# A change to a kernel

A Trainium2 kernel in Tile for eight cores. Each change is traced through the code before it is run; then its result is given, and at the end why.

## The inputs

From the reference program:

~~~python
D_MODEL = 1024
BATCH = 1
SEQ = 1024
DEPTH = 1
N_MIXERS = 3
MEM_LEN = 256
EPS = 1e-6
A_HEADS = 4
A_DQK = D_MODEL // 8
A_DV = D_MODEL // A_HEADS
A_CHUNK = 64
A_CONV = 4
A_IN = 2 * A_HEADS * A_DQK + 2 * A_HEADS * A_DV + 2 * A_HEADS
B_HEADS = 4
B_DK = D_MODEL // 8
B_DV = D_MODEL // B_HEADS
B_RANK = 16
B_TAU = 16.0
B_CHUNK = 32
B_IN = 2 * B_HEADS * B_DK + 2 * B_HEADS * B_DV + B_RANK
C_GROUP = 16
C_GROUPS = D_MODEL // C_GROUP
C_STATE = 64
DT_MIN = 1e-3
DT_MAX = 1e-1
X_HEADS = 4
X_DH = D_MODEL // X_HEADS
D_FF = ((8 * D_MODEL + 3 * 256 - 1) // (3 * 256)) * 256
kernel_name = 'hybrid_mlstm_gla_s5_xattn_swiglu'
F32 = jnp.float32
~~~

The reference program's inputs, by name, type and shape, before any split over the cores:

~~~text
x: bfloat16 [1, 1024, 1024]
mem: bfloat16 [1, 256, 1024]
norm_mix: bfloat16 [1, 1024]
norm_x: bfloat16 [1, 1024]
norm_ffn: bfloat16 [1, 1024]
norm_mem: bfloat16 [1024]
norm_final: bfloat16 [1024]
a_w_in: bfloat16 [1, 1024, 3080]
a_conv_w: bfloat16 [1, 4, 1024]
a_gate_b: bfloat16 [1, 8]
a_norm: bfloat16 [1, 1024]
a_w_out: bfloat16 [1, 1024, 1024]
b_w_in: bfloat16 [0, 1024, 3088]
b_gate_w2: bfloat16 [0, 16, 512]
b_gate_b: bfloat16 [0, 512]
b_norm: bfloat16 [0, 1024]
b_w_out: bfloat16 [0, 1024, 1024]
c_w_in: bfloat16 [0, 1024, 1024]
c_lam_re: bfloat16 [0, 64, 64]
c_lam_im: bfloat16 [0, 64, 64]
c_log_dt: bfloat16 [0, 64]
c_b_re: bfloat16 [0, 64, 64, 16]
c_b_im: bfloat16 [0, 64, 64, 16]
c_c_re: bfloat16 [0, 64, 16, 64]
c_c_im: bfloat16 [0, 64, 16, 64]
c_d: bfloat16 [0, 1024]
c_w_gate: bfloat16 [0, 1024, 1024]
c_b_gate: bfloat16 [0, 1024]
c_w_out: bfloat16 [0, 1024, 1024]
x_w_q: bfloat16 [1, 1024, 1024]
x_w_kv: bfloat16 [1, 1024, 2048]
x_w_o: bfloat16 [1, 1024, 1024]
f_w_gate: bfloat16 [1, 1024, 2816]
f_w_up: bfloat16 [1, 1024, 2816]
f_w_down: bfloat16 [1, 2816, 1024]
~~~

## The kernel

This version passes the check below. Parts that the changes do not touch are left out, as marked.

~~~python
import concourse.bass as bass
from concourse import mybir
from concourse.libnrt import PhysicalAddress, get_dma_mask_from_physical, logical_to_physical_core_id
from concourse.masks import make_identity
BF = mybir.dt.bfloat16
F32 = mybir.dt.float32
F16 = mybir.dt.float16
ACT = mybir.ActivationFunctionType
ALU = mybir.AluOpType
ENG = mybir.EngineType
# ... lines 11 to 17 stand in the diff
        "mem": (None, "hbm", None),
# ... lines 19 to 47 stand in the diff
    with ExitStack() as es:
        _body(tc, ins, outs, es)
def _body(tc, ins, outs, es):
    nc = tc.nc
    v, s, g, pe, sp = nc.vector, nc.scalar, nc.gpsimd, nc.tensor, nc.sync
    pid = nc.partition_id()
    head = pid // 2
    half = pid % 2
    x = ins["x"]
    w_in = ins["a_w_in"][0]
    con = es.enter_context(tc.sbuf_pool(name="con", bufs=1))
    ar = es.enter_context(tc.sbuf_pool(name="ar", bufs=1))
    ps = es.enter_context(tc.psum_pool(name="ps", bufs=4))
    es.enter_context(tc.manual_schedule(engines={ENG.PE, ENG.Activation, ENG.DVE, ENG.SP, ENG.Pool}))
    KB = 1024
    def A(kb, shape, dt, name):
        return ar.tile(shape, dt, name=name, offset=int(round(kb * KB)))
    def mm(shape, name, dt=F32):
        return ps.tile(shape, dt, name=name, tag="mm", bufs=4)
    def tr(shape, name, dt=F16):
        return ps.tile(shape, dt, name=name, tag="tr", bufs=2)
    def one(shape, name, tag, dt=F32):
        return ps.tile(shape, dt, name=name, tag=tag, bufs=1)
    def dep(inst, on):
        tc.add_manual_dep(inst.ins, on.ins.name, mybir.DependencyInfo(mybir.DependencyClass.Sync, mybir.DependencyReason.DATA))
    chain = []
    def load(out, in_, after=None, window=3):
        i = sp.dma_start(out=out, in_=in_)
        if window and len(chain) >= window:
            dep(i, chain[-window])
        if after is not None:
            dep(i, after)
        chain.append(i)
        return i
    xt = [A(2 * c, [128, 1024], BF, f"x{c}") for c in range(4)]
    wqk = A(8, [128, 8, 256], BF, "wqk")
    wk = A(12, [128, 8, 256], BF, "wk")
    wq = A(16, [128, 8, 256], BF, "wq")
    wqT = A(20, [128, 2, 1024], BF, "wqT")
    memt = A(24, [128, 1024], BF, "memt")
    memT = A(26, [128, 8, 128], F16, "memT")
    wv = A(28, [128, 8, 256], BF, "wv")
    wo = A(32, [128, 2, 1024], BF, "wo")
    wvo = A(36, [128, 8, 512], BF, "wvo")
    z = A(44, [128, 2, 520], F16, "z")
    kT = A(46.5, [128, 2, 128], F16, "kT")
    vT = A(47, [128, 2, 128], BF, "vT")
    xT = A(48, [128, 8, 516], F16, "xT")
    xhn = A(56.5, [3, 1024], F16, "xhn")
    mub = A(60, [128, 512], F32, "mub")
    mb = A(62, [128, 512], F32, "mb")
    mbm = A(64, [128, 4, 128], F32, "mbm")
    qd = A(66, [128, 512], F32, "qd")
    dd = [A(o, [128, 512 - 128 * i], F32, f"d{i}") for i, o in enumerate((68, 70, 120, 121))]
    qkT = A(72, [128, 2, 512], F16, "qkT")
    sg = A(74, [128, 4, 256], F32, "sg")
    vx = A(78, [128, 4, 258], F16, "vx")
    pts = [A(80.25 + 1 * c, [128, 512 - 128 * c], F16, f"p{c}") for c in range(3)] + [A(83.25, [128, 128], F16, "p3")]
    str_ = A(84, [128, 8, 264], F16, "str")
    kw = A(88.25, [128, 4, 128], F16, "kw")
    hs = A(89.25, [128, 8, 2, 64], F16, "hs")
    qb = A(91.25, [128, 512], F16, "qb")
    yb = [A(92.25 + 0.5 * i, [128, 256], F16, f"y{i}") for i in range(4)]
    st = A(94.25, [128, 264], F16, "st")
    c0 = A(94.8125, [128, 264], F16, "c0")
# ... lines 113 to 128 stand in the diff
    hb1 = A(L + 40, [128, 1024], F16, "hb1")
# ... lines 130 to 147 stand in the diff
    for i in range(2):
        s.dma_start(out=vecA[8 + 4 * i:12 + 4 * i, :], in_=ins["a_conv_w"][0][:, bass.ds(head * 128 + 512 * i, 128)])
    wg8 = con.tile([128, 8, 8], BF, name="wg8")
    for c in range(4):
        load(xt[c][:], x[0, bass.ds(half * 512 + c * 128, 128), :], window=0)
    load(xh[:], x[0, bass.ds(half * 509, 3), :], window=0)
    load(wg8[:], kp(w_in[:, 3072:3080]), window=0)
    load(wqk[:, :, 128:256], kp(w_in[:, bass.ds(512 + head * 128, 128)]), window=0)
    load(wqk[:, :, 0:128], kp(w_in[:, bass.ds(head * 128, 128)]), window=0)
    load(wvo[:, :, 0:256], kp(w_in[:, bass.ds(1024 + head * 256, 256)]))
    load(memt[:], ins["mem"][0])
    load(wk[:], kp(ins["x_w_kv"][0][:, bass.ds(head * 256, 256)]))
    load(wq[:], kp(ins["x_w_q"][0]))
    load(wvo[:, :, 256:512], kp(w_in[:, bass.ds(2048 + head * 256, 256)]))
    load(wv[:], kp(ins["x_w_kv"][0][:, bass.ds(1024 + head * 256, 256)]))
    load(wo[:], kp(ins["x_w_o"][0]))
    idf = con.tile([128, 128], F32, name="idf")
    make_identity(nc, idf[:])
    ident = con.tile([128, 128], BF, name="ident")
    v.tensor_copy(ident[:], idf[:])
    idh = con.tile([128, 128], F16, name="idh")
    v.tensor_copy(idh[:], idf[:])
    ones = con.tile([128, 128], F32, name="ones")
    g.memset(ones[:], 1.0)
    tri = con.tile([128, 128], F32, name="tri")
    g.affine_select(out=tri[:], in_=ones[:], compare_op=ALU.is_ge, fill=0.0, base=0, pattern=[[1, 128]], channel_multiplier=-1)
    bigm = con.tile([128, 128], F32, name="bigm")
    g.memset(bigm[:], -BIG)
    g.affine_select(out=bigm[:], in_=bigm[:], compare_op=ALU.is_ge, fill=BIG, base=0,
                    pattern=[[1, 128]], channel_multiplier=-1)
    sel = con.tile([128, 4, 128], F32, name="sel")
    v.tensor_copy(sel[:], idf[:, 0:4].unsqueeze(2).broadcast_to([128, 4, 128]))
    rT = con.tile([128, 128], F32, name="rT")
    v.memset(rT[:], 0.0)
    Ml = con.tile([128, 128], F32, name="Ml")
    v.memset(Ml[:], 0.0)
    two = con.tile([128, 2], F32, name="two")
    g.memset(two[:, 0:1], 0.0)
    g.memset(two[:, 1:2], 1.0)
    epsc = con.tile([128, 1], F32, name="epsc")
    g.memset(epsc[:], EPS)
    hf = con.tile([128, 1], F32, name="hf")
    v.tensor_copy(hf[:], two[:, bass.ds(half, 1)])
    lfp = con.tile([128, 5], F32, name="lfp")
    g.memset(lfp[:, 0:1], 0.0)
    msg = con.tile([128, 4], F32, name="msg")
    g.memset(msg[:], 0.0)
    g.memset(vx[:, :, 256:258], 1.0)
    g.memset(st[:, 256:264], 0.0)
    gb = con.tile([128, 8], BF, name="gb")
    g.dma_start(out=gb[:], in_=ins["a_gate_b"][0:1, :].broadcast_to([128, 8]))
    vecB = con.tile([26, 128], BF, name="vecB")
    g.dma_start(out=vecB[0:8, :], in_=ins["norm_mem"].rearrange("(k p) -> k p", p=128))
    g.dma_start(out=vecB[8:16, :], in_=ins["norm_x"][0].rearrange("(k p) -> k p", p=128))
    g.dma_start(out=vecB[16:24, :], in_=ins["norm_ffn"][0].rearrange("(k p) -> k p", p=128))
    g.dma_start(out=vecB[24:26, :], in_=ins["a_norm"][0].rearrange("(k p) -> k p", p=128))
    s.preload_act_table_set("natural_log_exp_and_others")
    wz = con.tile([128, 512], BF, name="wz")
    v.memset(wz[:], 0.0)
    def warm_pe(n):
        p = mm([128, 512], "pwz")
        for _ in range(n):
            pe.matmul(p[:], wz[:, 0:128], wz[:], start=True, stop=True)
    def rstd(r, ss, n=1024.0):
        s.activation(r, ss, ACT.Ln, scale=1.0 / n, bias=epsc[0:r.shape[0], :])
        s.activation(r, r, ACT.Exp, scale=-0.5)
    def sumsq(eng, src, out, n=128):
        if eng == "s":
            s.activation(junks[0:n, 0:src.shape[-1]], src, ACT.Square, accum_out=out)
        else:
            v.scalar_tensor_tensor(out=junkv[0:n, 0:src.shape[-1]], in0=src, scalar=1.0, in1=src, op0=ALU.mult, op1=ALU.mult, accum_out=out)
    ssx = con.tile([128, 5], F32, name="ssx")
    rx = con.tile([128, 5], F32, name="rx")
    v.memset(ssx[:], 1.0)
    warm_pe(10)
    pga = tr([128, 16], "pga", BF)
    pe.transpose(pga[:], vecA[:], ident[0:16, 0:16])
    ga = con.tile([128, 16], F32, name="ga")
    v.tensor_copy(ga[:], pga[:])
    gmix = ga[:, 0:8]
    for m in range(8):
        g.tensor_scalar(out=dg[:, m, :], in0=ident[:], scalar1=ga[:, 8 + m:9 + m], scalar2=None, op0=ALU.mult)
# ... lines 230 to 232 left out
    for k in range(8):
        pt = (mm if k % 2 else tr)([128, 512], f"ptr{k}", BF)
        for c in range(4):
            pe.transpose(pt[:, c * 128:(c + 1) * 128], xt[c][:, k * 128:(k + 1) * 128], ident[:])
        if k in (1, 4, 6):
            s.activation(xT[:, k, 4:516], pt[:], ACT.Copy, scale=gmix[:, k:k + 1])
        else:
            v.tensor_scalar(out=xT[:, k, 4:516], in0=pt[:], scalar1=gmix[:, k:k + 1], scalar2=None, op0=ALU.mult)
    sumsq("s", xt[3][:], ssx[:, 3:4])
    sumsq("v", xh[:], ssx[0:3, 4:5], n=3)
    rstd(rx[:], ssx[:])
    pk = mm([128, 512], "pk")
    for k in range(8):
        pe.matmul(pk[:], wqk[:, k, 128:256], xT[:, k, 4:516], start=(k == 0), stop=(k == 7))
    pg = one([128, 4, 8], "pg", "b0")
# ... lines 248 to 250 left out
    prT = tr([4, 128], "prT", F32)
    pe.transpose(prT[:], rx[:, 0:4], idf[:])
    v.tensor_copy(rT[0:4, :], prT[:])
    v.tensor_scalar(out=xhn[:], in0=xh[:], scalar1=rx[0:3, 4:5], scalar2=None, op0=ALU.mult)
    gt = con.tile([128, 4, 8], F32, name="gt")
    v.tensor_tensor(out=gt[:], in0=pg[:], in1=rx[:, 0:4].unsqueeze(2).broadcast_to([128, 4, 8]), op=ALU.mult)
    v.tensor_tensor(out=gt[:], in0=gt[:], in1=gb[:].unsqueeze(1).broadcast_to([128, 4, 8]), op=ALU.add)
# ... lines 258 to 262 left out
    v.scalar_tensor_tensor(out=ng[:], in0=fg, scalar=-1.0, in1=fg, op0=ALU.mult, op1=ALU.min)
    v.tensor_copy(ig[:], gt[:, :, bass.ds(head, 1)])
    ig = ig[:, :, 0]
    s.activation(ng[:], ng[:], ACT.Exp)
    s.activation(ng[:], ng[:], ACT.Ln, bias=1.0)
    pq = mm([128, 512], "pq")
    def qproj(ks):
        for k in ks:
            pe.matmul(pq[:], wqk[:, k, 0:128], xT[:, k, 4:516], start=(k == 0), stop=(k == 7))
    qproj(range(0, 2))
    prb = mm([128, 512], "prb")
    for c in range(4):
        pe.matmul(prb[:, c * 128:(c + 1) * 128], sel[:, c, :], rT[:], start=True, stop=True)
    s.copy(rb[:], prb[:])
    pth = tr([128, 8, 4], "pth", F16)
    for k in range(8):
        pe.transpose(pth[:, k, 0:3], xhn[:, k * 128:(k + 1) * 128], idh[0:3, 0:3])
    v.tensor_tensor(out=xT[:, :, 1:4], in0=pth[:, :, 0:3], in1=gmix.unsqueeze(2).broadcast_to([128, 8, 3]), op=ALU.mult)
    lf = con.tile([128, 4], F32, name="lf")
    v.scalar_tensor_tensor(out=lf[:], in0=fg, scalar=0.0, in1=ng[:], op0=ALU.min, op1=ALU.subtract)
    v.tensor_tensor_scan(out=lfp[:, 1:5], data0=ones[:, 0:4], data1=lf[:], initial=0.0, op0=ALU.mult, op1=ALU.add)
    v.tensor_tensor(out=z[:, 1, 4:516], in0=pk[:], in1=rb[:], op=ALU.mult)
    rxh = con.tile([128, 4], F32, name="rxh")
    v.tensor_scalar(out=rxh[:], in0=rx[:, 0:4], scalar1=0.5, scalar2=None, op0=ALU.mult)
    qproj(range(2, 5))
    ph = one([128, 2, 4], "ph", "b1")
    for i in (1, 0):
        for k in range(8):
            pe.matmul(ph[:, i, 0:3], wqk[:, k, i * 128:(i + 1) * 128], xT[:, k, 1:4], start=(k == 0), stop=(k == 7))
    v.tensor_scalar(out=z[:, :, 1:4], in0=ph[:, :, 0:3], scalar1=hf[:], scalar2=None, op0=ALU.mult)
    pF = tr([128, 8], "pF", F32)
    pe.matmul(pF[:, 0:5], ones[:], lfp[:], start=True, stop=False)
    pe.matmul(pF[:, 0:4], tri[:], lf[:], start=False, stop=True)
    u = con.tile([128, 4], F32, name="u")
    v.tensor_tensor(out=u[:], in0=ig, in1=pF[:, 0:4], op=ALU.subtract)
    Fc = con.tile([128, 5], F32, name="Fc")
    v.tensor_copy(Fc[:], pF[:, 0:5])
    qproj(range(5, 8))
    ssm = con.tile([128, 1], F32, name="ssm")
    rm = con.tile([128, 1], F32, name="rm")
    sumsq("s", memt[:], ssm[:])
    rstd(rm[:], ssm[:])
    def conv_mm(i):
        p = mm([128, 512], f"pc{i}")
        for j in range(4):
            pe.matmul(p[:], dg[:, 4 * i + j, :], z[:, i, 1 + j:513 + j], start=(j == 0), stop=(j == 3))
        s.activation(ee[i][:], p[:], ACT.Tanh, scale=0.5)
        return p
    def conv_act(i, p):
        v.scalar_tensor_tensor(out=qkT[:, i, :], in0=ee[i][:], scalar=1.0, in1=p[:], op0=ALU.add, op1=ALU.mult)
    def vproj(c2):
        p = mm([128, 2, 256], f"pv{c2}")
        for c in (2 * c2, 2 * c2 + 1):
            for k in range(8):
                pe.matmul(p[:, c % 2, :], xT[:, k, 4 + c * 128:132 + c * 128], wvo[:, k, 0:256], start=(k == 0), stop=(k == 7))
        for c in (2 * c2, 2 * c2 + 1):
            s.activation(vx[:, c, 0:256], p[:, c % 2, :], ACT.Copy, scale=rx[:, c:c + 1])
    def oproj(c2, which):
        p = mm([128, 2, 256], f"po{c2}{which[0]}")
        for c in which:
            for k in range(8):
                pe.matmul(p[:, c, :], xT[:, k, 4 + (2 * c2 + c) * 128:132 + (2 * c2 + c) * 128], wvo[:, k, 256:512], start=(k == 0), stop=(k == 7))
        for c in which:
            s.activation(sg[:, 2 * c2 + c, :], p[:, c, :], ACT.Tanh, scale=rxh[:, 2 * c2 + c:2 * c2 + c + 1])
    pc1 = conv_mm(1)
    puT = tr([4, 128], "puT", F32)
    pe.transpose(puT[:], u[:], idf[:])
    v.tensor_tensor_scan(out=Ml[0:4, :], data0=ones[0:4, :], data1=puT[:], initial=-1e30, op0=ALU.mult, op1=ALU.max)
    v.tensor_tensor(out=z[:, 0, 4:516], in0=pq[:], in1=rb[:], op=ALU.mult)
    pgb = tr([128, 26], "pgb", BF)
    pe.transpose(pgb[:], vecB[:], ident[0:26, 0:26])
    conv_act(1, pc1)
    gn = con.tile([128, 26], F32, name="gn")
    v.tensor_copy(gn[:], pgb[:])
    gmem, gffn = gn[:, 0:8], gn[:, 16:24]
    pmb = one([128, 512], "pmb", "b0")
    for c in range(4):
        pe.matmul(pmb[:, c * 128:(c + 1) * 128], sel[:, c, :], Ml[:], start=True, stop=True)
    pmt = tr([128, 4], "pmt", F32)
    pe.transpose(pmt[:], Ml[0:4, :], idf[0:4, 0:4])
    vproj(0)
    v.tensor_copy(mub[:, 0:128], pmb[:, 0:128])
    for c in range(1, 4):
        v.tensor_scalar(out=mub[:, c * 128:(c + 1) * 128], in0=pmb[:, c * 128:(c + 1) * 128], scalar1=mub[:, c * 128 - 1:c * 128], scalar2=None, op0=ALU.max)
    nme = con.tile([128, 1], F32, name="nme")
    v.tensor_scalar(out=nme[:], in0=mub[:, 511:512], scalar1=0.0, scalar2=-1.0, op0=ALU.max, op1=ALU.mult)
    v.tensor_tensor(out=msg[:, 0:1], in0=Fc[:, 4:5], in1=nme[:], op=ALU.subtract)
    rec = con.tile([128, 8, 4], F32, name="rec")
    _broadcast(tc, rec, rec[:], msg[:], "R p f -> S p R f", "repeat")
    ws = con.tile([128, 4], F32, name="ws")
    s.activation(ws[:], u[:], ACT.Exp, bias=nme[:])
    muc = con.tile([128, 4], F32, name="muc")
    v.tensor_copy(muc[:, 0:1], pmt[:, 0:1])
    v.tensor_tensor(out=muc[:, 1:4], in0=pmt[:, 1:4], in1=mub[:].rearrange("p (c t) -> p c t", c=4)[:, 0:3, 127], op=ALU.max)
    ptk = tr([128, 512], "ptk", F16)
    for c in range(4):
        pe.transpose(ptk[:, c * 128:(c + 1) * 128], qkT[:, 1, c * 128:(c + 1) * 128], idh[:])
    for c in range(4):
        v.tensor_scalar(out=kw[:, c, :], in0=ptk[:, c * 128:(c + 1) * 128], scalar1=ws[:, c:c + 1], scalar2=None, op0=ALU.mult)
    vproj(1)
    SC = 0.25 * 128.0 ** -0.5
    pc0 = conv_mm(0)
    memn = memt[:].bitcast(F16)
    v.tensor_scalar(out=memn, in0=memt[:], scalar1=rm[:], scalar2=None, op0=ALU.mult)
    pst = one([128, 512], "pst", "b1")
    for c in range(4):
# ... lines 369 to 375 stand in the diff
        pw = tr([128, 1024], f"pw{e}", BF)
        for k in range(8):
            pe.transpose(pw[:, k * 128:(k + 1) * 128], wq[:, k, e * 128:(e + 1) * 128], ident[:])
        s.copy(wqT[:, e, :], pw[:])
    src = head * 2
    m0 = con.tile([128, 1], F32, name="m0")
    v.tensor_tensor(out=memT[:], in0=pmm[:], in1=gmem.unsqueeze(2).broadcast_to([128, 8, 128]), op=ALU.mult)
    conv_act(0, pc0)
    v.tensor_tensor(out=m0[:], in0=rec[:, bass.ds(src, 1), 0], in1=hf[:], op=ALU.mult)
    v.tensor_scalar(out=mb[:], in0=mub[:], scalar1=m0[:], scalar2=None, op0=ALU.max)
    enm = con.tile([128, 4], F32, name="enm")
    v.scalar_tensor_tensor(out=enm[:], in0=muc[:], scalar=m0[:], in1=Fc[:, 0:4], op0=ALU.max, op1=ALU.add)
    gxs = con.tile([128, 8], F32, name="gxs")
    v.tensor_scalar(out=gxs[:], in0=gn[:, 8:16], scalar1=1.0 / 16, scalar2=None, op0=ALU.mult)
    gan = con.tile([128, 2], F32, name="gan")
    v.tensor_scalar(out=gan[:], in0=gn[:, 24:26], scalar1=0.5, scalar2=None, op0=ALU.mult)
    def decay(c):
        n = 512 - c * 128
        if c < 3:
            s.activation(dd[c][:, 128:n], mb[:, (c + 1) * 128:512], ACT.Exp, scale=-1.0, bias=u[:, c:c + 1])
        s.activation(dd[c][:, 0:128], mbm[:, c, :], ACT.Exp, scale=-1.0, bias=u[:, c:c + 1])
# ... lines 397 to 441 stand in the diff
    for j in range(4):
        for c in range(j + 1):
            pe.matmul(pn[j][:, 0:257], pts[c][:, (j - c) * 128:(j - c + 1) * 128], vx[:, c, 0:257], start=(c == 0), stop=False)
        pe.matmul(pn[j][:, 0:257], qb[:, j * 128:(j + 1) * 128], c0[:, 0:257], start=False, stop=True)
        v.scalar_tensor_tensor(out=sg[:, j, :], in0=sg[:, j, :], scalar=1.0, in1=pn[j][:, 0:256], op0=ALU.add, op1=ALU.mult)
        v.tensor_copy(dn[:, j:j + 1], pn[j][:, 256:257])
        s.activation(junks[:, 0:256], pn[j][:, 0:256], ACT.Square, accum_out=ssh[:, j:j + 1])
    pvm = one([128, 2, 128], "pvm", "b0")
# ... lines 450 to 455 stand in the diff
    v.scalar_tensor_tensor(out=dn[:], in0=dn[:], scalar=256.0 * EPS, in1=dn[:], op0=ALU.mult, op1=ALU.mult)
    v.tensor_tensor(out=ssh[:], in0=ssh[:], in1=dn[:], op=ALU.add)
    v.tensor_copy(vT[:], pvm[:])
    ch = con.tile([128, 4], F32, name="ch")
    s.activation(ch[:], ssh[:], ACT.Ln, scale=1.0 / 256)
    s.activation(ch[:], ch[:], ACT.Exp, scale=-0.5)
    py = [tr([128, 512], f"py{k}", F16) for k in range(2)]
    for j in range(4):
        if j == 1:
            s.activation(yb[j][:], sg[:, j, :], ACT.Copy, scale=ch[:, j:j + 1])
        else:
            v.tensor_scalar(out=yb[j][:], in0=sg[:, j, :], scalar1=ch[:, j:j + 1], scalar2=None, op0=ALU.mult)
        for k in range(2):
            pe.transpose(py[k][:, j * 128:(j + 1) * 128], yb[j][:, k * 128:(k + 1) * 128], idh[:])
# ... lines 470 to 475 stand in the diff
            pe.matmul(pvl[:], vT[:, e, :], wo[:, e, n * 512:(n + 1) * 512], start=(e == 0), stop=(e == 1))
        (s.copy if n else v.tensor_copy)(vl[:, n * 512:(n + 1) * 512], pvl[:])
    _broadcast(tc, va, va[:], vl[:], "R p f -> S p R f", "repeat")
    warm_pe(7)
    for k in range(8):
        load(wout[:, k, :], ins["a_w_out"][0][k * 128:(k + 1) * 128, :])
# ... lines 482 to 495 stand in the diff
    ss1 = con.tile([128, 2], F32, name="ss1")
    def wo_mm(n, ks):
        for k in ks:
            hh = k // 2
            pe.matmul(po[n][:], ha[:, k % 2, 2 * hh:2 * hh + 2, :], wout[:, k, hv[n]], start=(k == 0), stop=(k == 7))
    def to_ptb(dst, src_t, n, idt):
        for k in range(4):
            pe.transpose(dst[n][:, k, :], src_t[:, (4 * n + k) * 128:(4 * n + k + 1) * 128], idt[:])
    wo_mm(0, range(8))
    v.tensor_tensor(out=hb1[:, hv[0]], in0=po[0][:], in1=xres[:, hv[0]], op=ALU.add)
    sumsq("s", hb1[:, hv[0]], ss1[:, 0:1])
    wo_mm(1, range(6))
    to_ptb(ptb, hb1, 0, idh)
    s.copy(hT1[:, 0:4, :], ptb[0][:])
    wo_mm(1, range(6, 8))
    v.tensor_tensor(out=hb1[:, hv[1]], in0=po[1][:], in1=xres[:, hv[1]], op=ALU.add)
    sumsq("s", hb1[:, hv[1]], ss1[:, 1:2])
    r1 = con.tile([128, 1], F32, name="r1")
    mx = con.tile([128, 4], F32, name="mx")
    sm = con.tile([128, 4], F32, name="sm")
# ... lines 516 to 522 stand in the diff
    to_ptb(ptb, hb1, 1, idh)
# ... lines 524 to 533 stand in the diff
        one_ = slice(hh, hh + 1)
        v.tensor_reduce(out=mx[:, one_], in_=psc[hh][:], axis=mybir.AxisListType.X, op=ALU.max)
        v.tensor_scalar(out=mx[:, one_], in0=mx[:, one_], scalar1=r1[:], scalar2=-1.0, op0=ALU.mult, op1=ALU.mult)
        s.activation(pr[:, hh, :], psc[hh][:], ACT.Exp, scale=r1[:], bias=mx[:, one_], accum_out=sm[:, one_])
    def normalise(hh):
        one_ = slice(hh, hh + 1)
        v.reciprocal(sm[:, one_], sm[:, one_])
        v.tensor_scalar(out=pr[:, hh, :], in0=pr[:, hh, :], scalar1=sm[:, one_], scalar2=None, op0=ALU.mult)
    def to_pT(b):
# ... lines 543 to 630 stand in the diff
        v.tensor_tensor(out=h3[:, hv[n]], in0=pd[n][:], in1=h2[:, hv[n]], op=ALU.add)
        sumsq("s", h3[:, hv[n]], ss3[:, n:n + 1])
    g.tensor_tensor(out=hg[:, hv[0]], in0=h3[:, hv[0]], in1=gfin[:, hv[0]], op=ALU.mult)
    v.tensor_tensor(out=hg[:, hv[1]], in0=h3[:, hv[1]], in1=gfin[:, hv[1]], op=ALU.mult)
    v.tensor_tensor(out=r3[:], in0=ss3[:, 0:1], in1=ss3[:, 1:2], op=ALU.add)
# ... lines 636 to 648 stand in the diff
~~~

## The check

Each version is built for the chip and then run in the instruction-level simulator with its race detector on. The run must end, and the outputs must be finite and agree with the reference within bounds. A version can fail by a data race, a semaphore race, a deadlock, NaN or inf, wrong values, a read of memory that it has not written, or a refusal by the build. The simulator fills memory that was never written with NaN and refuses most reads of bytes that still belong to an earlier tile. Tile gives a tile its slot at its first write; tiles of one tag take their slots in the order in which the code first writes them, while other ready work may be reordered; a deadlock over slots is found when the kernel is built.

## Change 1, to the kernel above

~~~diff
--- before.py
+++ after.py
@@ -11,7 +11,9 @@
 GROUPS = [list(range(8))]
 EPS = 1e-6
 BIG = 3.0e38
-NCH = 11
+WIDTHS = (256, 256, 256, 256, 256, 128)
+NCH = len(WIDTHS)
+PAIRS = [[0, 1], [2, 3], [4, 5], [6, 7]]
 def input_shard_spec():
     head = ("core_a", "core_b")
     return {
@@ -19,29 +21,43 @@
         "x_w_q": (None, None, head),
         "x_w_o": (None, head, None),
         "a_norm": (None, head),
+        "f_w_gate": (None, None, "hbm"),
+        "f_w_up": (None, None, "hbm"),
+        "f_w_down": (None, "hbm", None),
     }
 def _broadcast(tc, out_tile, out_ap, in_ap, pattern, mode):
     with tc.collective(replica_groups=GROUPS, shared_outs=[out_tile[:]], sems=1) as cc:
         (recv,) = cc.sems
         inc = cc.remote_dma_broadcast_einops(out_ap, in_ap, remote_sem=recv, **{mode: pattern})
         cc.wait_inc(recv, inc, acquire=[out_tile[:]])
-def _gather_to_rank0(tc, out_tile, in_tile):
+def _phys(arm):
+    rank = arm.logical % 8
+    return rank, [logical_to_physical_core_id(arm.logical - rank + r, arm.node_id_4, trn_type="TRN2") for r in range(8)]
+def _swap_in_pair(tc, out_tile, in_tile):
+    with tc.collective(replica_groups=GROUPS, shared_outs=[out_tile[:]], sems=1, alternate_barrier_sems=True) as cc:
+        (recv,) = cc.sems
+        for arm in tc.SwitchCoreId([ENG.Pool], n=128):
+            rank, phys = _phys(arm)
+            mask = get_dma_mask_from_physical(phys[rank], phys[rank ^ 1])
+            to = PhysicalAddress.from_phys(phys[rank ^ 1], node_id=arm.node_id_4)
+            cc.remote_dma(out_tile[:], in_tile[:], remote_sem=recv, pid=to.pnc, routing_id=to.rid, dma_engine_mask=mask)
+            cc.wait_inc(recv, bin(mask).count("1"), acquire=[out_tile[:]])
+def _gather_to_rank0(tc, same_die, other_die, in_tile):
     halves = (slice(0, 512), slice(512, 1024))
-    with tc.collective(replica_groups=GROUPS, shared_outs=[out_tile[:]], sems=3) as cc:
+    landing = [same_die, *other_die]
+    with tc.collective(replica_groups=GROUPS, shared_outs=[t[:] for t in landing], sems=3) as cc:
         for arm in tc.SwitchCoreId([ENG.Pool], n=128):
-            rank = arm.logical % 8
-            phys = [logical_to_physical_core_id(arm.logical - rank + r, arm.node_id_4, trn_type="TRN2") for r in range(8)]
+            rank, phys = _phys(arm)
             masks = [get_dma_mask_from_physical(p, phys[0]) for p in phys]
             engines = [bin(m).count("1") for m in masks]
             if rank == 0:
-                cc.wait_entry_barrier(synchronizes=[out_tile[:]])
-                cc.wait_inc(cc.sems[0], sum(engines[1:4]), acquire=[out_tile[:, 1:4, :]])
-                for h in range(2):
-                    cc.wait_inc(cc.sems[1 + h], sum(engines[4:]), acquire=[out_tile[:, 4:8, halves[h]]])
+                cc.wait_entry_barrier(synchronizes=[t[:] for t in landing])
+                for i, n in enumerate((sum(engines[1:4]), sum(engines[4:]), sum(engines[4:]))):
+                    cc.wait_inc(cc.sems[i], n, acquire=[landing[i][:]])
                 continue
             to = PhysicalAddress.from_phys(phys[0], node_id=arm.node_id_4)
-            for n, cols in enumerate([slice(0, 1024)] if rank < 4 else halves):
-                cc.remote_dma(out_tile[:, rank, cols], in_tile[:, cols], remote_sem=cc.sems[0 if rank < 4 else 1 + n],
+            for i, dst, cols in ((0, same_die, slice(0, 1024)),) if rank < 4 else ((1, other_die[0], halves[0]), (2, other_die[1], halves[1])):
+                cc.remote_dma(dst[:, rank - (1 if rank < 4 else 4), :], in_tile[:, cols], remote_sem=cc.sems[i],
                               pid=to.pnc, routing_id=to.rid, dma_engine_mask=masks[rank])
 def kernel(tc, ins, outs):
     from contextlib import ExitStack
@@ -113,16 +129,21 @@
     wout = A(96, [128, 8, 1024], BF, "wout")
     ha = A(112, [128, 2, 8, 64], F16, "ha")
     vl = A(114, [128, 1024], BF, "vl")
-    al = A(116, [128, 8, 128], F16, "al")
+    als = [A(116 + i, [128, 4, 128], F16, f"al{i}") for i in range(2)]
     xres = A(118, [128, 1024], BF, "xres")
     xh = A(120, [3, 1024], BF, "xh")
     ee = [A(122 + 2 * i, [128, 512], F32, f"e{i}") for i in range(2)]
     rb = A(126, [128, 512], F32, "rb")
     dg = A(128, [128, 8, 128], BF, "dg")
-    wgu = [A(12 * c, [128, 8, 2, 256], BF, f"wgu{c}") for c in range(NCH)]
-    wd = [A(12 * c + 8, [128, 2, 1024], BF, f"wd{c}") for c in range(NCH)]
+    wgu = [A(12 * c, [128, 8, 2, w], BF, f"wgu{c}") for c, w in enumerate(WIDTHS)]
+    wd = [A(12 * c + w // 32, [128, w // 128, 1024], BF, f"wd{c}") for c, w in enumerate(WIDTHS)]
+    hx = A(96, [128, 1026], BF, "hx")
+    hy = A(98.5, [128, 1026], BF, "hy")
+    sent = A(101, [128, 1024], F32, "sent")
+    got = A(105, [128, 1024], F32, "got")
+    aTs = [[A(84 + 3 * o + 0.5 * c, [128, 2, 128], BF, f"aT{o}_{c}") for c in range(NCH)] for o in range(2)]
     L = 132
-    aa = A(L, [128, 8, 8, 128], F16, "aa")
+    aas = [A(L + 8 * i, [128, 8, 4, 128], F16, f"aa{i}") for i in range(2)]
     va = A(L + 16, [128, 8, 1024], BF, "va")
     h1 = A(L + 32, [128, 1024], F32, "h1")
     h2 = A(L + 36, [128, 1024], F32, "h2")
@@ -130,18 +151,20 @@
     hT1 = A(L + 42, [128, 8, 128], F16, "hT1")
     pr = A(L + 44, [128, 4, 256], BF, "pr")
     pT = A(L + 46, [128, 8, 128], BF, "pT")
-    hT2 = A(L + 48, [128, 8, 128], BF, "hT2")
     gfin = A(L + 50, [128, 1024], BF, "gfin")
     junkv = A(L + 52, [128, 1024], BF, "junkv")
     junks = A(L + 54, [128, 1024], BF, "junks")
     hb2 = A(L + 40, [128, 1024], BF, "hb2")
     slb = [A(L + 42 + i, [128, 256], F32, f"sl{i}") for i in range(2)]
     ab = [A(L + 44 + 0.5 * i, [128, 256], BF, f"a{i}") for i in range(3)]
-    aTb = [A(L + 46 + 0.5 * i, [128, 2, 128], BF, f"aT{i}") for i in range(3)]
     h3 = A(L, [128, 1024], F32, "h3")
     hg = A(L + 4, [128, 1024], F32, "hg")
     fo = A(L + 8, [128, 1024], BF, "fo")
-    fa = A(L + 16, [128, 8, 1024], BF, "fa")
+    same_die = A(L + 16, [128, 3, 1024], BF, "same_die")
+    other_die = [A(L + 22 + 4 * i, [128, 4, 512], BF, f"other_die{i}") for i in range(2)]
+    hT2 = hx[:, 0:1024].rearrange("p (k t) -> p k t", k=8)
+    hTy = hy[:, 0:1024].rearrange("p (k t) -> p k t", k=8)
+    r2, ry = (t[:, 1024:1026].bitcast(F32) for t in (hx, hy))
     kp = lambda ap: ap.rearrange("(k p) n -> p k n", p=128)
     vecA = con.tile([16, 128], BF, name="vecA")
     s.dma_start(out=vecA[0:8, :], in_=ins["norm_mix"][0].rearrange("(k p) -> k p", p=128))
@@ -369,7 +392,7 @@
         pe.matmul(pst[:, 0:257], kw[:, c, :], vx[:, c, 0:257], start=(c == 0), stop=(c == 3))
     st_done = v.tensor_copy(st[:, 0:257], pst[:, 0:257])
     _broadcast(tc, str_, str_[:], st[:], "R p f -> S p R f", "repeat")
-    pmm = tr([128, 8, 128], "pmm", F16)
+    pmm = mm([128, 8, 128], "pmm", F16)
     for k in range(8):
         pe.transpose(pmm[:, k, :], memn[:, k * 128:(k + 1) * 128], idh[:])
     for e in range(2):
@@ -397,45 +420,49 @@
     pSs = {}
     def scores_in(c):
         n = 512 - c * 128
-        pSs[c] = mm([128, 512], f"pS{c}")
+        pSs[c] = mm([128, 512], f"pS{c}") if c < 2 else one([128, 512], f"pS{c}", f"b{c - 2}")
         pe.matmul(pSs[c][:, 0:n], qkT[:, 1, c * 128:(c + 1) * 128], qkT[:, 0, c * 128:512], start=True, stop=True)
     def weigh(c):
         n = 512 - c * 128
         v.scalar_tensor_tensor(out=pts[c][:, 0:n], in0=pSs[c][:, 0:n], scalar=SC, in1=dd[c][:, 0:n], op0=ALU.mult, op1=ALU.mult)
-    oproj(0, (0,))
+    def a_part(q):
+        pa = mm([128, 4, 128], f"pa{q}")
+        for k in range(4):
+            for e in range(2):
+                pe.matmul(pa[:, k, :], wqT[:, e, (q * 4 + k) * 128:(q * 4 + k + 1) * 128], kT[:, e, :], start=(e == 0), stop=(e == 1))
+        return pa
+    def a_out(q, pa):
+        return v.tensor_tensor(out=als[q][:], in0=pa[:], in1=gxs[:, q * 4:q * 4 + 4].unsqueeze(2).broadcast_to([128, 4, 128]), op=ALU.mult)
+    def a_send(q):
+        _broadcast(tc, aas[q], aas[q][:].rearrange("p r k m -> p r (k m)"), als[q][:].rearrange("p k m -> p (k m)"), "R p f -> S p R f", "repeat")
+    oproj(0, (0, 1))
+    v.tensor_tensor(out=mbm[:], in0=mb[:].rearrange("p (c t) -> p c t", c=4), in1=bigm[:].unsqueeze(1).broadcast_to([128, 4, 128]), op=ALU.max)
     pkm = mm([128, 4, 128], "pkm")
     for i in range(2):
         for k in range(8):
             pe.matmul(pkm[:, i, :], wk[:, k, i * 128:(i + 1) * 128], memT[:, k, :], start=(k == 0), stop=(k == 7))
-    v.tensor_copy(kT[:], pkm[:, 0:2, :])
-    v.tensor_tensor(out=mbm[:], in0=mb[:].rearrange("p (c t) -> p c t", c=4), in1=bigm[:].unsqueeze(1).broadcast_to([128, 4, 128]), op=ALU.max)
     s.activation(qd[:], mb[:], ACT.Exp, scale=-1.0, bias=m0[:])
     decay(0)
-    oproj(0, (1,))
-    v.scalar_tensor_tensor(out=qb[:], in0=qkT[:, 0, :], scalar=SC, in1=qd[:], op0=ALU.mult, op1=ALU.mult)
-    pas = []
-    for q in range(2):
-        pa = mm([128, 4, 128], f"pa{q}")
-        for k in range(4):
-            for e in range(2):
-                pe.matmul(pa[:, k, :], wqT[:, e, (q * 4 + k) * 128:(q * 4 + k + 1) * 128], kT[:, e, :], start=(e == 0), stop=(e == 1))
-        al_done = v.tensor_tensor(out=al[:, q * 4:q * 4 + 4, :], in0=pa[:], in1=gxs[:, q * 4:q * 4 + 4].unsqueeze(2).broadcast_to([128, 4, 128]), op=ALU.mult)
-    _broadcast(tc, aa, aa[:].rearrange("p r k m -> p r (k m)"), al[:].rearrange("p k m -> p (k m)"), "R p f -> S p R f", "repeat")
     decay(1)
     decay(2)
     decay(3)
     s.activation(enm[:], enm[:], ACT.Exp, scale=-1.0)
+    v.scalar_tensor_tensor(out=qb[:], in0=qkT[:, 0, :], scalar=SC, in1=qd[:], op0=ALU.mult, op1=ALU.mult)
+    v.tensor_copy(kT[:], pkm[:, 0:2, :])
     scores_in(0)
     weigh(0)
-    scores_in(1)
-    weigh(1)
     oproj(1, (0, 1))
     s.preload_act_table_set("natural_log_exp_and_others")
+    scores_in(1)
+    scores_in(2)
+    scores_in(3)
+    pa = a_part(0)
+    weigh(1)
+    weigh(2)
+    weigh(3)
+    al_done = a_out(0, pa)
+    a_send(0)
     v.tensor_scalar(out=c0[:, 0:257], in0=str_[:, bass.ds(src, 1), 0:257].rearrange("p o f -> p (o f)"), scalar1=hf[:], scalar2=None, op0=ALU.mult)
-    scores_in(2)
-    weigh(2)
-    scores_in(3)
-    weigh(3)
     pn = [mm([128, 512], f"pn{j}") for j in range(4)]
     ssh = con.tile([128, 4], F32, name="ssh")
     dn = con.tile([128, 4], F32, name="dn")
@@ -450,6 +477,7 @@
     for i in range(2):
         for k in range(8):
             pe.matmul(pvm[:, i, :], wv[:, k, i * 128:(i + 1) * 128], memT[:, k, :], start=(k == 0), stop=(k == 7))
+    pa = a_part(1)
     ndn = con.tile([128, 4], F32, name="ndn")
     v.scalar_tensor_tensor(out=ndn[:], in0=dn[:], scalar=-1.0, in1=enm[:], op0=ALU.mult, op1=ALU.max)
     v.tensor_tensor(out=dn[:], in0=dn[:], in1=ndn[:], op=ALU.max)
@@ -470,6 +498,8 @@
     s.activation(hs[:, :, 0, :], py[0][:].rearrange("p (s t) -> p s t", s=8), ACT.Copy, scale=gan[:, 0:1])
     hs_done = v.tensor_scalar(out=hs[:, :, 1, :], in0=py[1][:].rearrange("p (s t) -> p s t", s=8), scalar1=gan[:, 1:2], scalar2=None, op0=ALU.mult)
     _broadcast(tc, ha, ha[:], hs[:], "R p S k t -> S p k R t", "rearrange")
+    a_out(1, pa)
+    a_send(1)
     for n in range(2):
         pvl = one([128, 512], f"pvl{n}", f"b{1 - n}")
         for e in range(2):
@@ -482,14 +512,13 @@
     load(xres[0:64, :], x[0, bass.ds(pid * 64, 64), :], after=st_done)
     load(xres[64:128, :], x[0, bass.ds(pid * 64 + 512, 64), :])
     load(gfin[:], ins["norm_final"][:].unsqueeze(0).broadcast_to([128, 1024]))
-    for c in range(NCH):
-        for i, w in enumerate(("f_w_gate", "f_w_up")):
-            if c < 2:
-                for q in range(2):
-                    load(wgu[c][:, 4 * q:4 * q + 4, i, :], kp(ins[w][0][q * 512:(q + 1) * 512, c * 256:(c + 1) * 256]), after=hs_done if (c, i, q) == (1, 0, 0) else None)
-            else:
-                load(wgu[c][:, :, i, :], kp(ins[w][0][:, c * 256:(c + 1) * 256]))
-        load(wd[c][:], kp(ins["f_w_down"][0][c * 256:(c + 1) * 256, :]), after=al_done if c == 0 else None)
+    for c, w in enumerate(WIDTHS):
+        cols = slice(c * 256, c * 256 + w)
+        for i, name in enumerate(("f_w_gate", "f_w_up")):
+            for q in range(2 if c < 2 else 1):
+                ks = slice(4 * q, 4 * q + 4) if c < 2 else slice(0, 8)
+                load(wgu[c][:, ks, i, :], kp(ins[name][0][ks.start * 128:ks.stop * 128, cols]), after=hs_done if (c, i, q) == (1, 0, 0) else None)
+        load(wd[c][:], kp(ins["f_w_down"][0][cols, :]), after=al_done if c == 0 else None)
     hv = [slice(0, 512), slice(512, 1024)]
     po = [one([128, 512], f"pw_{n}", f"b{n}") for n in range(2)]
     ptb = [tr([128, 4, 128], f"pt1_{n}", F16) for n in range(2)]
@@ -516,7 +545,7 @@
     psc = [mm([128, 256], f"psc{hh}") for hh in range(4)]
     def score(hh, ks):
         for k in ks:
-            pe.matmul(psc[hh][:], hT1[:, k, :], aa[:, 2 * hh:2 * hh + 2, k, :], start=(k == 0), stop=(k == 7))
+            pe.matmul(psc[hh][:], hT1[:, k, :], aas[k // 4][:, 2 * hh:2 * hh + 2, k % 4, :], start=(k == 0), stop=(k == 7))
     lo, hi = range(4), range(4, 8)
     score(0, lo)
     score(1, lo)
@@ -524,10 +553,9 @@
     v.tensor_copy(hT1[:, 4:8, :], ptb[1][:])
     v.tensor_tensor(out=r1[:], in0=ss1[:, 0:1], in1=ss1[:, 1:2], op=ALU.add)
     rstd(r1[:], r1[:])
-    score(2, lo)
     score(0, hi)
     score(1, hi)
-    score(2, hi)
+    score(2, range(8))
     score(3, range(8))
     ppt = [tr([128, 4, 128], f"ppt{b}", BF) for b in range(2)]
     def softmax(hh):
@@ -543,88 +571,98 @@
         for i in range(4):
             hh = 2 * b + i // 2
             pe.transpose(ppt[b][:, i, :], pr[:, hh, (i % 2) * 128:(i % 2 + 1) * 128], ident[:])
-    def times_v(b):
-        for n in range(2):
-            for k in range(4 * b, 4 * b + 4):
-                pe.matmul(po2[n][:], pT[:, k, :], va[:, k, hv[n]], start=(k == 0), stop=(k == 7))
     softmax(0)
     softmax(1)
     normalise(0)
+    softmax(2)
     normalise(1)
-    v.tensor_tensor(out=h1[:, hv[0]], in0=po[0][:], in1=xres[:, hv[0]], op=ALU.add)
     po2 = [mm([128, 512], f"po2_{n}") for n in range(2)]
     to_pT(0)
-    softmax(2)
-    s.copy(pT[:, 0:4, :], ppt[0][:])
+    v.tensor_copy(pT[:, 0:4, :], ppt[0][:])
     softmax(3)
     normalise(2)
     normalise(3)
-    v.tensor_tensor(out=h1[:, hv[1]], in0=po[1][:], in1=xres[:, hv[1]], op=ALU.add)
-    times_v(0)
+    for n in range(2):
+        v.tensor_tensor(out=h1[:, hv[n]], in0=po[n][:], in1=xres[:, hv[n]], op=ALU.add)
+    def times_v(n, ks):
+        for k in ks:
+            pe.matmul(po2[n][:], pT[:, k, :], va[:, k, hv[n]], start=(k == 0), stop=(k == 7))
+    times_v(0, lo)
+    times_v(1, range(0, 2))
     to_pT(1)
-    v.tensor_copy(pT[:, 4:8, :], ppt[1][:])
+    s.copy(pT[:, 4:8, :], ppt[1][:])
+    times_v(1, range(2, 4))
     ptc = [tr([128, 4, 128], f"pt2_{n}", BF) for n in range(2)]
     ss2 = con.tile([128, 2], F32, name="ss2")
-    for k in hi:
-        pe.matmul(po2[0][:], pT[:, k, :], va[:, k, hv[0]], start=False, stop=(k == 7))
+    times_v(0, hi)
     v.tensor_tensor(out=hb2[:, hv[0]], in0=po2[0][:], in1=h1[:, hv[0]], op=ALU.add)
     sumsq("s", hb2[:, hv[0]], ss2[:, 0:1])
-    for k in hi:
-        if k == 7:
-            to_ptb(ptc, hb2, 0, ident)
-        pe.matmul(po2[1][:], pT[:, k, :], va[:, k, hv[1]], start=False, stop=(k == 7))
+    times_v(1, range(4, 7))
+    to_ptb(ptc, hb2, 0, ident)
+    times_v(1, range(7, 8))
     v.tensor_tensor(out=hT2[:, 0:4, :], in0=ptc[0][:], in1=gffn[:, 0:4].unsqueeze(2).broadcast_to([128, 4, 128]), op=ALU.mult)
     v.tensor_tensor(out=hb2[:, hv[1]], in0=po2[1][:], in1=h1[:, hv[1]], op=ALU.add)
     pgu = {}
-    def gu_mm(c, ks):
-        if c not in pgu:
-            pgu[c] = mm([128, 512], f"pgu{c}")
+    hTs, rs = (hT2, hTy), (r2, ry)
+    def gu_mm(o, c, ks):
+        if (o, c) not in pgu:
+            pgu[o, c] = mm([128, 2 * WIDTHS[c]], f"pgu{o}_{c}")
         for k in ks:
-            pe.matmul(pgu[c][:], hT2[:, k, :], wgu[c][:, k, :, :].rearrange("p a n -> p (a n)"), start=(k == 0), stop=(k == 7))
-    gu_mm(0, lo)
+            pe.matmul(pgu[o, c][:], hTs[o][:, k, :], wgu[c][:, k, :, :].rearrange("p a n -> p (a n)"), start=(k == 0), stop=(k == 7))
+    gu_mm(0, 0, lo)
     to_ptb(ptc, hb2, 1, ident)
     for k in range(2):
         s.activation(hT2[:, 4 + k, :], ptc[1][:, k, :], ACT.Copy, scale=gffn[:, 4 + k:5 + k])
     v.tensor_tensor(out=hT2[:, 6:8, :], in0=ptc[1][:, 2:4, :], in1=gffn[:, 6:8].unsqueeze(2).broadcast_to([128, 2, 128]), op=ALU.mult)
     sumsq("s", hb2[:, hv[1]], ss2[:, 1:2])
-    gu_mm(1, lo)
-    r2 = con.tile([128, 1], F32, name="r2")
-    v.tensor_tensor(out=r2[:], in0=ss2[:, 0:1], in1=ss2[:, 1:2], op=ALU.add)
-    rstd(r2[:], r2[:])
+    gu_mm(0, 1, lo)
+    for t_ in (same_die, *other_die):
+        g.memset(t_[:], 0.0)
+    s2 = con.tile([128, 1], F32, name="s2")
+    v.tensor_tensor(out=s2[:], in0=ss2[:, 0:1], in1=ss2[:, 1:2], op=ALU.add)
+    s.activation(s2[:], s2[:], ACT.Ln, scale=1.0 / 1024, bias=epsc[:])
+    s.activation(r2, s2[:], ACT.Exp, scale=-0.5)
+    _swap_in_pair(tc, hy, hx)
     for n in range(2):
         v.tensor_tensor(out=h2[:, hv[n]], in0=po2[n][:], in1=h1[:, hv[n]], op=ALU.add)
-    gu_mm(0, hi)
-    gu_mm(1, hi)
+    gu_mm(0, 0, hi)
+    gu_mm(0, 1, hi)
+    def act(o, c):
+        p, w = pgu.pop((o, c)), WIDTHS[c]
+        i = o * NCH + c
+        s.activation(slb[i % 2][:, 0:w], p[:, 0:w], ACT.Silu, scale=rs[o])
+        v.scalar_tensor_tensor(out=ab[i % 3][:, 0:w], in0=p[:, w:2 * w], scalar=rs[o], in1=slb[i % 2][:, 0:w], op0=ALU.mult, op1=ALU.mult)
+    def act_t(o, c):
+        i, n = o * NCH + c, WIDTHS[c] // 128
+        pat = tr([128, 2, 128], f"pat{i}", BF)
+        for k in range(n):
+            pe.transpose(pat[:, k, :], ab[i % 3][:, k * 128:(k + 1) * 128], ident[:])
+        v.tensor_copy(aTs[o][c][:, 0:n, :], pat[:, 0:n, :])
+    def down(o, pd, n, cs):
+        for c in cs:
+            for k in range(WIDTHS[c] // 128):
+                pe.matmul(pd[n][:], aTs[o][c][:, k, :], wd[c][:, k, hv[n]], start=(c == 0 and k == 0), stop=(c == NCH - 1))
+    seq = [(o, c) for o in range(2) for c in range(NCH)]
+    for i, (o, c) in enumerate(seq):
+        if i > 1:
+            gu_mm(o, c, range(8))
+        act(o, c)
+        if i >= 2:
+            act_t(*seq[i - 2])
+    pds = [mm([128, 512], f"pds{n}") for n in range(2)]
+    act_t(*seq[-2])
+    down(1, pds, 0, range(NCH - 2))
+    act_t(*seq[-1])
+    down(1, pds, 0, range(NCH - 2, NCH))
+    v.tensor_copy(sent[:, hv[0]], pds[0][:])
+    down(1, pds, 1, range(NCH))
+    s.copy(sent[:, hv[1]], pds[1][:])
+    _swap_in_pair(tc, got, sent)
     pd = [one([128, 512], f"pd{n}", f"b{n}") for n in range(2)]
-    def gu(c):
-        if c > 1:
-            gu_mm(c, range(8))
-        p = pgu.pop(c)
-        s.activation(slb[c % 2][:], p[:, 0:256], ACT.Silu, scale=r2[:])
-        v.scalar_tensor_tensor(out=ab[c % 3][:], in0=p[:, 256:512], scalar=r2[:], in1=slb[c % 2][:], op0=ALU.mult, op1=ALU.mult)
-    def act_t(c):
-        pat = tr([128, 2, 128], f"pat{c}", BF)
-        for k in range(2):
-            pe.transpose(pat[:, k, :], ab[c % 3][:, k * 128:(k + 1) * 128], ident[:])
-        v.tensor_copy(aTb[c % 3][:], pat[:])
-    def down(c, ns=(0, 1)):
-        for n in ns:
-            for k in range(2):
-                pe.matmul(pd[n][:], aTb[c % 3][:, k, :], wd[c][:, k, hv[n]], start=(c == 0 and k == 0), stop=(c == NCH - 1 and k == 1))
-    for c in range(NCH):
-        gu(c)
-        if c >= 2:
-            act_t(c - 2)
-        if c >= 3:
-            down(c - 3)
-    act_t(NCH - 2)
-    down(NCH - 3)
-    act_t(NCH - 1)
     for n in range(2):
-        down(NCH - 2, (n,))
-        down(NCH - 1, (n,))
+        down(0, pd, n, range(NCH))
+        v.tensor_tensor(out=h2[:, hv[n]], in0=h2[:, hv[n]], in1=got[:, hv[n]], op=ALU.add)
     s.preload_act_table_set("natural_log_exp_and_others")
-    g.memset(fa[:], 0.0)
     ss3 = con.tile([128, 2], F32, name="ss3")
     r3 = con.tile([128, 1], F32, name="r3")
     for n in range(2):
@@ -636,13 +674,13 @@
     rstd(r3[:], r3[:])
     v.tensor_scalar(out=fo[:, hv[0]], in0=hg[:, hv[0]], scalar1=r3[:], scalar2=None, op0=ALU.mult)
     s.activation(fo[:, hv[1]], hg[:, hv[1]], ACT.Copy, scale=r3[:])
-    _gather_to_rank0(tc, fa, fo)
+    _gather_to_rank0(tc, same_die, other_die, fo)
     ov = [outs[0][0, q * 512:(q + 1) * 512, :].rearrange("(r t) d -> t r d", t=64) for q in range(2)]
     rows = [slice(0, 64), slice(64, 128)]
     for q in range(2):
         (s, sp)[q].dma_start(out=ov[q][:, 0, :], in_=fo[rows[q], :])
     for q in range(2):
-        (s, sp)[q].dma_start(out=ov[q][:, 1:4, :], in_=fa[rows[q], 1:4, :])
+        (s, sp)[q].dma_start(out=ov[q][:, 1:4, :], in_=same_die[rows[q], :, :])
     for n in range(2):
         for q in range(2):
-            (s, sp)[q].dma_start(out=ov[q][:, 4:8, hv[n]], in_=fa[rows[q], 4:8, hv[n]])
+            (s, sp)[q].dma_start(out=ov[q][:, 4:8, hv[n]], in_=other_die[n][rows[q], :, :])
~~~

### Trace

1. The hunks in order.
   - Constants: `NCH` goes from 11 to 6 through `WIDTHS`; `PAIRS` is added.
   - Shard spec: `f_w_gate`, `f_w_up` and `f_w_down` are split on "hbm".
   - Helpers: `_swap_in_pair` is new; `_gather_to_rank0` gets three landing tiles.
   - Arena: `als`, `aas`, `wgu`, `wd`, `hx`, `hy`, `sent`, `got`, `aTs`, `same_die` and `other_die` are new or reshaped; `r2` and `hT2` become views of `hx`.
   - `pmm` moves from tag tr to mm.
   - Scores: `pS2` and `pS3` use b0 and b1; the a projection is split into `a_part`, `a_out` and `a_send`.
   - `a_part(1)` follows `pvm`, and its send follows `ha`.
   - Weight loads loop over `WIDTHS`.
   - Scores, softmax and `times_v` are reordered.
   - The FFN runs for two token sets with two swaps; gather and output DMAs use the new tiles.

2. Widths. D_FF is 11·256 = 2816. `mem` has 256 rows on "hbm" and `memt` holds 128, so that axis has size 2. Each core holds 1408 columns, and 5·256 + 128 = 1408. For c=5, `cols` is 1280:1408. `PAIRS` is never read. A core applies its half to its own tokens and its partner's, then exchanges the second product. Summed, that covers all 2816 columns if ranks r and r^1 hold different halves; `half = pid % 2` and `aas[..][:, 2*hh:2*hh+2]`, joining two 128-row memory halves, agree with that.

3. Arena bytes. `wgu[c]` is 8·2·256·2 = 8192 B and `wd[c]` 4096 B, a 12 KiB stride. For c=5, `wgu` is 60–64 and `wd` 64–66. `hx` takes 2052 B at 96 and `hy` starts at 98.5. `sent` is 101–105 and `got` 105–109. `aTs` spans 84–87 and 87–90. `aas` are 132–140 and 140–148, `same_die` 148–154, `other_die` 154–162. The new tiles that are live together do not overlap. The fp32 view in `hx` starts at byte 2048, a legal multiple of 4.

4. Can the loads overwrite live data? `wd[1]` at 20–24 covers `wqT`, which `a_part(1)` now reads later than `al_done`. The `after=` edge covers only `a_out(0)`, but the matmuls reading `wqT` precede the load in the code, so Tile's access history adds the wait. Can SP stalling there block PE? `a_part(1)` needs `wqT`, `kT` and an mm slot, none of which comes from a later load. No cycle.

5. Tag mm, four slots. From pc1 on, first writes run pc1, pv0, pv1, pc0, pmm, po0, pkm, pS0, po1, pS1, pa0, pn0..pn3, pa1, pwz, psc0..3, po2_0, po2_1, the pgu tiles, pds0, pds1.
   - pS0 follows pc0, whose last reader is `conv_act(0, pc0)`, earlier on Vector.
   - po1 needs pmm freed by the `memT` product, already issued.
   - pa0 needs pkm freed by the `kT` copy. That copy stands before `weigh(0)` and waits on nothing later on PE.
   - pn0 needs `weigh(0)`, pn2 `weigh(1)`, pn3 `a_out(0)`; all precede the pn loop.
   - pa1 needs the readers of pn0, which do not need pa1.
   - pgu0_2 needs po2_0 freed by the `h2` addition after `_swap_in_pair`. Does Vector wait for the swap there? The addition reads only `po2` and `h1`, so no.
   - pds0 needs pgu1_2, freed by `act(1, 2)`.
   No slot cycle appears.

6. Tags b0, b1 and tr. b0 goes pg, pmb, pS2, pvm, pvl1, pw_0, pd0; b1 goes ph, pst, pS3, pvl0, pw_1, pd1. `pst` is drained by `st_done` before `scores_in(3)`. `weigh(2)` precedes `pvm`. The `po` readers, now one loop over `h1`, end long before `pd`. In tr, `ppt`, `ptc` and each `pat` are drained before the second following tile. Closed by the named readers.

7. Accumulation. `times_v(0, lo)` starts bank po2_0 at k=0 and `times_v(0, hi)` stops it at k=7; po2_1 runs 0–1, 2–3, 4–6, 7. They are different banks, so `first_mm` in one leaves the other's bits alone, as the Trainium skill's PSUM page states. `down` starts once at c=0, k=0, and stops at c=5, which has one k.

8. FFN trips. i=0 and 1 use the early `gu_mm`. At i=2, (0,2), `act_t(0,0)` follows. At i=6, (1,0) reads `hTy` and `ry`. At i=11, w=128 gives p[:, 0:128] and p[:, 128:256] of a 256-wide tile, and `act_t(1,3)`. Then `act_t(1,4)`, `down` c=0..3, `act_t(1,5)`, `down` c=4,5. Each `aTs[o][c]` is written before its reader; c=5 writes and reads only k=0. With three `ab` slots, trip i's write reuses slot i-3, transposed at trip i-1.

9. First swap: are all bytes of `hx` written? Columns 0–511, 512–767 and 768–1023 come from the three `hT2` writes, 1024–1025 from the Exp into `r2`. All precede the call. `hy` is filled by the partner and claimed by `acquire=[out_tile[:]]`.

10. Can the partner write `hy` while this core still reads `wout` in those bytes? `shared_outs` names `hy` to the entry barrier. In addition, the Pool memset of `same_die` overlaps `va`, so it waits for the last `times_v`, and `wo_mm` comes before that on PE. The skill's TensorE page says matmuls complete in program order. Pool reaches the swap only afterwards, so readiness follows the last `wout` read even without relying on the tile release. `got` comes later on the same path.

11. Semaphores. A swap ends after hearing only its partner; could a fast core signal a later barrier before a slow one consumed the present one? Both swaps carry `alternate_barrier_sems=True`. Passing the second eight-core barrier means every core entered it, hence finished the first swap. The exact allocation for the following gather is inside the builder and not printed. `recv` counts bits of the outgoing mask while the arrivals use the partner's mask; equality needs symmetry within the pair, a builder function's property.

12. Gather. Ranks 1–3 go to index 0–2 of `same_die`; ranks 4–7 to 0–3 of each `other_die`. Rank 0 waits for sum(engines[1:4]) and twice sum(engines[4:]). The DMA outputs match, [64,3,1024] and [64,4,512]. Other cores' landing tiles were zeroed, so their output reads are of written bytes.

13. Score half. `aas[k // 4]` with `k % 4` matches `als[q]` holding k=4q..4q+3. `mbm` precedes `decay(0)`; `qb` follows `qd`; `kT` is written before `a_part(0)`. ACT's decays do not wait on later Vector work. Operands stay legal: the Pool compute work added is SBUF memsets.

14. Weighing. No printed line shows a fault. The riskiest new access is the remote write into `hy` over old `wout` bytes, closed by the memset wait before the barrier. The remaining doubts are the barrier semaphores and mask symmetry in step 11. The forecast is a pass.

Verdict before the run: it passes the check (chance of passing: 77 in 100).

### Result

The version produced NaN or inf.

~~~text
concourse.bass_interp.WorkerFailure: Worker process crashed during simulation: 3 (exit code 1)
Worker 3 raised bass_rust.NonfiniteError: hx_178 has 2 nan elements, 0.0015229044834307991%
~~~

## Trying a fix

Worker 3 found 2 NaN in `hx_178`. The printed percentage is 2 out of 131328, which is 128·1026: the whole `hx` tile read as bfloat16, as the first `_swap_in_pair(tc, hy, hx)` sends it. Columns 1024 and 1025 are one fp32 `r2`, written through `.bitcast(F32)`. Its low sixteen bits are mantissa, and as a bfloat16 they are NaN or inf whenever the eight exponent positions are all ones, about one row in 256. The `r2, ry` view line set this off. A repair has to send a scale whose every bfloat16 element is a finite number. Splitting `r2` into a rounded value and its residual does so, and the receiver adds them. Rounding alone would lose precision. `sent` and `got` are fp32 throughout and carry no such view.

~~~diff
--- before.py
+++ after.py
@@ -165,5 +165,6 @@
     hT2 = hx[:, 0:1024].rearrange("p (k t) -> p k t", k=8)
     hTy = hy[:, 0:1024].rearrange("p (k t) -> p k t", k=8)
-    r2, ry = (t[:, 1024:1026].bitcast(F32) for t in (hx, hy))
+    r2 = con.tile([128, 1], F32, name="r2")
+    ry = con.tile([128, 1], F32, name="ry")
     kp = lambda ap: ap.rearrange("(k p) n -> p k n", p=128)
     vecA = con.tile([16, 128], BF, name="vecA")
@@ -604,5 +605,5 @@
     v.tensor_tensor(out=hb2[:, hv[1]], in0=po2[1][:], in1=h1[:, hv[1]], op=ALU.add)
     pgu = {}
-    hTs, rs = (hT2, hTy), (r2, ry)
+    hTs, rs = (hT2, hTy), (r2[:], ry[:])
     def gu_mm(o, c, ks):
         if (o, c) not in pgu:
@@ -622,5 +623,7 @@
     v.tensor_tensor(out=s2[:], in0=ss2[:, 0:1], in1=ss2[:, 1:2], op=ALU.add)
     s.activation(s2[:], s2[:], ACT.Ln, scale=1.0 / 1024, bias=epsc[:])
-    s.activation(r2, s2[:], ACT.Exp, scale=-0.5)
+    s.activation(r2[:], s2[:], ACT.Exp, scale=-0.5)
+    v.tensor_copy(hx[:, 1024:1025], r2[:])
+    v.tensor_tensor(out=hx[:, 1025:1026], in0=r2[:], in1=hx[:, 1024:1025], op=ALU.subtract)
     _swap_in_pair(tc, hy, hx)
     for n in range(2):
@@ -647,4 +650,6 @@
         if i > 1:
             gu_mm(o, c, range(8))
+        if i == NCH:
+            v.tensor_tensor(out=ry[:], in0=hy[:, 1024:1025], in1=hy[:, 1025:1026], op=ALU.add)
         act(o, c)
         if i >= 2:
~~~

Both sent columns become ordinary finite bfloat16 numbers, and their sum restores the scale to about sixteen bits. `ry` is formed at trip 6, before `act(1, 0)`, from bytes named in `acquire=`, so it waits for the arrival where that trip had to wait anyway. All of `hx` is still written before the swap. The two small tiles add little space. The remaining risk is a fault hidden behind this stop: barrier semaphores, the overlaid arena bytes, or the gather. Chance of passing: 77 in 100.

The patched version passed the check.

The pass bears out that the bf16 reading of the fp32 scale was the fault; the patched version was not run on a chip. The patch only quiets the check: a plain copy would carry the bits of the fp32 scale intact. It does so by sending two finite columns, and gives up the exact fp32 copy: the partner applies a scale kept to about sixteen bits, while the owner keeps its full `r2`. That `_swap_in_pair` is the reading that tripped is likely, since the message names no instruction. The printed code shows no second such view to mend. The try says that a repair "has to send a scale whose every bfloat16 element is a finite number"; that is too strict, since the scale could instead travel as fp32 in a tile declared so, as `sent` does.

## Why change 1 failed

The rule that decides the case is the check's: a version fails by NaN or inf. The message counts the elements of the whole of `hx` as bfloat16, so the tile was tested in the dtype of the view that read it, which for the swap's `in_tile[:]`, a read with no bitcast, is the declared bfloat16. Before the change `r2` was its own tile, `con.tile([128, 1], F32, name="r2")`, and was never sent, so nothing read its half-words as numbers.

On a chip the swap is a same-dtype copy, which the Trainium skill's DMA page describes as a memcpy, so only the checker objects.

The trace in hindsight. Step 9 stood at the place and asked too little: "are all bytes of `hx` written?" It took written bytes for finite values. What went unchecked was the dtype under which the whole tile is read. The `bitcast(F32)` line and the check's own "NaN or inf" were both printed. Step 3 looked at that same view and tested only its alignment. Step 14's "No printed line shows a fault" and its forecast of a pass were therefore wrong, and its remaining doubts lay elsewhere.

Step 11 is also loose. It says a swap "ends after hearing only its partner". `cc.wait_inc` executes nothing by default; it orders later accesses to the buffers in `acquire=`. Step 12's "Rank 0 waits" has the same flaw: the later reads of the landing tiles wait. The failing run stopped on `hx` and settles neither point; the patched version keeps those lines and passed.

To carry over. When a change packs an fp32 value into a bf16 tile through `bitcast` and then sends the whole tile under its declared dtype, check that every element is finite in that dtype, as well as written.
